# A change to a kernel

A Trainium2 kernel in Tile. Each change is traced through the code before it is run; then its result is given, and at the end why.

## The inputs

From the reference program:

~~~python
D_MODEL = 2048
BATCH = 1
SEQ = 512
DEPTH = 1
N_META = 16
CONV_W = D_MODEL // 2
N_CONV_GROUPS = 16
CONV_K = 3
RWKV_W = D_MODEL // 2
HEAD_N = 64
N_RWKV_HEADS = RWKV_W // HEAD_N
DECAY_LORA = 96
AAA_LORA = 96
GATE_LORA = 256
D_FF = 5632
FFN_K = 3
RMS_EPS = 1e-6
GN_EPS = 64e-5
DECAY_SCALE = math.exp(-0.5)
CONV_COLS = 3 * CONV_W
RWKV_COLS = 3 * RWKV_W + DECAY_LORA + AAA_LORA + GATE_LORA
IN_COLS = CONV_COLS + RWKV_COLS
kernel_name = "hymba_conv_rwkv7_hybrid_layer"
_drawn_inputs = setup_inputs
def setup_inputs(seed: int = 0) -> dict:
    key = jax.random.key(seed)
    ks = jax.random.split(key, 24)
    f32 = jnp.float32
    nrm = lambda k, shape, s: jax.random.normal(k, shape, f32) * s
    d = D_MODEL
    return {
        "x": nrm(ks[0], (BATCH, SEQ, d), 1.0),
        "meta_tokens": nrm(ks[1], (N_META, d), 1.0),
        "g_pre_mix": 1.0 + nrm(ks[2], (d,), 0.05),
        "w_in": nrm(ks[3], (d, IN_COLS), d ** -0.5),
        "conv_w": nrm(ks[4], (CONV_K, CONV_W), CONV_K ** -0.5),
        "mu_rwkv": jax.random.uniform(ks[5], (RWKV_COLS,), f32, 0.1, 0.9),
        "w_decay_up": nrm(ks[6], (DECAY_LORA, RWKV_W), 0.1 * DECAY_LORA ** -0.5),
        "w0": nrm(ks[7], (RWKV_W,), 0.5) - 0.5,
        "a_up": nrm(ks[8], (AAA_LORA, RWKV_W), 0.1 * AAA_LORA ** -0.5),
        "a0": nrm(ks[9], (RWKV_W,), 0.1),
        "g_up": nrm(ks[10], (GATE_LORA, RWKV_W), GATE_LORA ** -0.5),
        "k_k": 0.85 + nrm(ks[11], (RWKV_W,), 0.05),
        "k_a": 1.0 + nrm(ks[12], (RWKV_W,), 0.05),
        "r_k": nrm(ks[13], (N_RWKV_HEADS, HEAD_N), 0.1),
        "ln_x_w": 1.0 + nrm(ks[14], (RWKV_W,), 0.05),
        "ln_x_b": nrm(ks[15], (RWKV_W,), 0.02),
        "w_out": nrm(ks[16], (CONV_W + RWKV_W, d), (CONV_W + RWKV_W) ** -0.5),
        "g_post_mix": 1.0 + nrm(ks[17], (d,), 0.05),
        "g_pre_ffn": 1.0 + nrm(ks[18], (d,), 0.05),
        "w_gate_up": nrm(ks[19], (d, 2 * D_FF), d ** -0.5),
        "conv_ffn": nrm(ks[20], (FFN_K, D_FF), FFN_K ** -0.5),
        "w_down": nrm(ks[21], (D_FF, d), D_FF ** -0.5),
        "g_post_ffn": 1.0 + nrm(ks[22], (d,), 0.05),
    }
def setup_inputs(seed=0):
    import zlib
    import numpy as np
    out = dict(_drawn_inputs(seed))
    spreads = {}
    factors = {'w_decay_up': 8.0,
     'a_up': 3.415,
     'a0': 2.672,
     'k_k': 8.0,
     'ln_x_w': 3.116,
     'ln_x_b': 7.673}
    for name, (base, spread) in spreads.items():
        noise = np.random.default_rng([zlib.crc32(name.encode()), seed]).standard_normal(out[name].shape)
        drawn = base * np.exp(spread * noise) if base else spread * noise
        out[name] = __import__('jax').numpy.asarray(drawn.astype(out[name].dtype))
    for name, factor in factors.items():
        out[name] = (out[name] * factor).astype(out[name].dtype)
    return out
~~~

## The kernel

This version passes the check below. Parts that the changes do not touch are left out, as marked.

~~~python
import math
import concourse.bass as bass
import concourse.tile as tile
from concourse import mybir
F32 = mybir.dt.float32
F32R = mybir.dt.float32r
AF = mybir.ActivationFunctionType
ALU = mybir.AluOpType
AX = mybir.AxisListType
PSUM = bass.MemoryType.PSUM
DRAM = bass.MemoryType.DRAM
D = 2048
SEQ = 512
META = 16
L = SEQ + META
KT = D // 128
CW = 1024
NP = 8
C = 32
NC = 17
LP = NC * C
T0 = META - 2
TY = L - T0
FF = 5632
NF = FF // 128
GF = 4
NG = NF // GF
EPS = 1e-6
GN_EPS = 64e-5
DS = math.exp(-0.5)
COLS = {}
NCOL = 0
for _n, _w in (("g_pre", KT), ("mu", 28), ("w0", NP), ("a0", NP), ("k_k", NP), ("k_a", NP), ("r_k", NP),
               ("lnw", NP), ("lnb", NP), ("conv_w", 3 * NP), ("g_post", KT), ("g_ffn", KT),
               ("conv_ffn", 3 * NF), ("g_post_ffn", KT)):
    COLS[_n] = NCOL
    NCOL += _w
T_WD, T_AD, T_GD, T_K, T_R, T_V, T_CC, T_CH, T_CB = 0, 1, 2, 4, 12, 20, 28, 36, 44
# ... lines 39 to 51 stand in the diff
    nc = tc.nc
    V, S, G, PE, SP = nc.vector, nc.scalar, nc.gpsimd, nc.tensor, nc.sync
    from contextlib import ExitStack
    ctx = ExitStack()
    cp = ctx.enter_context(tc.tile_pool(name="cp", bufs=1))
    ap = ctx.enter_context(tc.tile_pool(name="ap", bufs=1))
    wp = ctx.enter_context(tc.tile_pool(name="wp", bufs=2))
    mp = ctx.enter_context(tc.tile_pool(name="mp", bufs=2, space=PSUM))
# ... lines 60 to 81 stand in the diff
        V.tensor_tensor(out=lo, in0=raw, in1=hi.bitcast(F32), op=ALU.subtract)
        return hi, lo
    def gemm(src, mov, spans, first=None, into=None, kept=None, parts=1):
        for ku in range(KT // 4):
            if kept is not None:
                hi, lo = kept[ku]
            else:
                hi, lo = wload(src[ku], into and into[ku]) if ku or first is None else first
            for k4 in range(4):
                k = ku * 4 + k4
                ws = slice(k4 * 128, k4 * 128 + 128)
                xh, xl = mov[k]
                for pi, (w, x) in enumerate(((hi, xh), (hi, xl), (lo, xh))):
                    for o, a, b in spans:
                        PE.matmul(o, w[:, ws], x[:, a:b], start=(k == 0 and pi == 0),
                                  stop=(k == KT - 1 and pi == 2))
                    if pi == 2 or parts == 3:
                        yield
    def run(g):
        for _ in g:
            pass
    def split(x, hi, lo, scale=None):
        if scale is None:
            S.copy(hi, x)
            V.tensor_tensor(out=lo, in0=x, in1=hi.bitcast(F32), op=ALU.subtract)
        else:
            S.activation(out=hi, in_=x, func=AF.Copy, scale=scale)
            V.scalar_tensor_tensor(out=lo, in0=x, scalar=scale, in1=hi.bitcast(F32), op0=ALU.mult, op1=ALU.subtract)
    def a_tiles(k, n):
        hi = ap.tile([128, L], F32R, name=f"ahi{k}")
        lo = ap.tile([128, L], F32R, name=f"alo{k}")
        return hi[:, :n], lo[:, :n]
    def rsqrt_guess(m, r, q):
        S.activation(out=r, in_=m, func=AF.Abs_reciprocal_sqrt)
        S.activation(out=q, in_=r, func=AF.Square)
        V.tensor_tensor(out=q, in0=m, in1=q, op=ALU.mult)
    def rms(ss, r, m, q, psp, tag, pb=2):
        n = r.shape[-1]
        ps = psp.tile([128, 512], F32, name="psn", tag=tag, bufs=pb)[:, :n]
        for i, x in enumerate(ss):
            PE.matmul(ps, ones, x, start=(i == 0), stop=(i == len(ss) - 1))
        V.tensor_scalar(out=m, in0=ps, scalar1=1.0 / D, scalar2=EPS, op0=ALU.mult, op1=ALU.add)
        rsqrt_guess(m, r, q)
        V.tensor_scalar(out=q, in0=q, scalar1=-0.5, scalar2=1.5, op0=ALU.mult, op1=ALU.add)
        V.tensor_tensor(out=r, in0=r, in1=q, op=ALU.mult)
    HL = ((0, 264), (264, 528))
# ... lines 128 to 133 stand in the diff
            G.memset(t, 0.0)
            SUV.append(t)
        AT = p1.tile([128, 2, NC, C], F32, name="AT")
        xs = []
        ss = []
        for k in range(KT):
            xr = p1.tile([128, LP], F32, name="krv"[k % 3], bufs=2)[:, :L]
            SP.dma_start(xr, I["xT"][k])
            if k == 1:
                SP.dma_start(par[:, KT:], I["par"][:, KT:])
                V.tensor_scalar(out=omu[:, :28], in0=par[:, COLS["mu"]:COLS["mu"] + 28], scalar1=-1.0, scalar2=1.0,
                                op0=ALU.mult, op1=ALU.add)
# ... lines 146 to 152 stand in the diff
            split(xr, hi, lo, pc("g_pre", k))
            xs.append((hi, lo))
            sq = p1.tile([128, LP], F32, name=("sg", "al", "t1", "t2", "t3", "Pi")[k if k < 2 else 2 + k % 4])[:, :L]
            S.activation(out=sq, in_=xr, func=AF.Square)
            if k < 2:
                ss.append(sq)
            else:
                (G, V)[k % 2].tensor_tensor(out=ss[k % 2], in0=ss[k % 2], in1=sq, op=ALU.add)
        norm1 = []
        def inproj(t, halves, into=None):
            ps = mp.tile([128, 2, 512], F32, name="mps")
            yield from gemm(I["w_in"][t], xs, [(ps[:, i, :b - a], a, b) for i, (a, b) in enumerate(halves)],
                            first if t == 0 else None, into, None, 1 if t in (T_WD, T_AD) else PARTS)
            return ps
        def evac(ps, t0, o, halves):
            rstd = norm1[0]
            if halves[0][1] - halves[0][0] == halves[1][1] - halves[1][0]:
                n = halves[0][1] - halves[0][0]
                a = halves[0][0]
                V.tensor_tensor(out=o[:, a - t0:a - t0 + 2 * n].rearrange("p (a b) -> p a b", a=2),
                                in0=ps[:, :, :n], in1=rstd[:, a:a + 2 * n].rearrange("p (a b) -> p a b", a=2),
                                op=ALU.mult)
            else:
                for i, (a, b) in enumerate(halves):
                    V.tensor_tensor(out=o[:, a - t0:b - t0], in0=ps[:, i, :b - a], in1=rstd[:, a:b], op=ALU.mult)
        def shift(ps, mi, o):
# ... lines 179 to 181 left out
            G.memset(zm[:, 0:1], 0.0)
            S.activation(out=zm[:, 1:], in_=z, func=AF.Copy, scale=pc("mu", mi))
            V.scalar_tensor_tensor(out=o, in0=z, scalar=omu[:, mi:mi + 1], in1=zm[:, :L], op0=ALU.mult, op1=ALU.add)
        def shifted(t, o):
            shift((yield from inproj(t, HL)), t, o)
        blkr = p1.tile([128, 128], F32R, name="blkr")
        V.tensor_copy(blkr, blk)
        def parts(x, hi, lo):
            split(x[:, :L], hi[:, :L], lo[:, :L])
            return hi, lo
        def blocksum(x):
            for a, b in HL:
                yield a, b, auxmm([(blkr, x[0]), (blkr, x[1])], a, b)
        def rtile(name):
            return p1.tile([128, LP], F32R, name=name)
        def auxmm(terms, a, b):
            ps = aux.tile([128, 512], F32, name="aux")
            for i, (w, x) in enumerate(terms):
                PE.matmul(ps[:, :b - a], w, x[:, a:b], start=(i == 0), stop=(i == len(terms) - 1))
# ... lines 201 to 203 left out
        def lora_in(t):
            if t == T_WD:
                wad = p1.tile(xr_shape, F32R, name="XR", bufs=2).rearrange("p a b c d -> p (a b c d)")
                wd, ad = inproj(t, HL), inproj(T_AD, HL, [
                    (wad[:, 1024 * i:1024 * i + 512], wad[:, 1024 * i + 512:1024 * i + 1024]) for i in range(KT // 4)])
                for _ in range(KT):
                    next(wd)
                    yield
                    if _ >= LAG:
                        next(ad)
                        yield
                for _ in range(max(0, LAG - LATE)):
                    next(ad)
                    yield
                ps0 = yield from wd
                rstd = p1.tile([128, L], F32, name="rstd")
                m, q = p1.tile([128, LP], F32, name="t1"), p1.tile([128, LP], F32, name="t2")
                for a, b in HL:
                    rms([x[:, a:b] for x in ss], rstd[:, a:b], m[:, a:b], q[:, a:b], aux, "aux")
                norm1.append(rstd)
# ... lines 224 to 228 left out
                S.activation(out=o, in_=o, func=AF.Tanh)
                split(o, *lox[0])
                o = tb[:, L:2 * L]
                shift((yield from ad), T_AD, o)
                split(o, *lox[1])
            else:
                o = p1.tile([128, 2 * C * C + C], F32, name="tb")[:, :L]
                yield from shifted(t, o)
                S.activation(out=o, in_=o, func=AF.Sigmoid)
                split(o, *lox[2 + t - T_GD])
        lsp = [[dp.tile([128, L], F32, name=f"l{n}{P}") for n in range(4)] for P in range(NP)]
        def lora(P, n):
# ... lines 241 to 243 left out
            raw, hi, lo = p1.tile([128, 256], F32, name="lr")[:, :m], w[:, :m], w[:, 512:512 + m]
            SP.dma_start(raw, I["lora"][P, :, 128 * n:128 * n + m])
            split(raw, hi, lo)
            terms = []
            for k in range(m // 128):
                x, ws = lox[n + k], slice(128 * k, 128 * k + 128)
                terms += [(hi[:, ws], x[0]), (hi[:, ws], x[1]), (lo[:, ws], x[0])]
            o = p1.tile([128, L], F32, name="lo")
            for a, b in HL:
                ps = auxmm(terms, a, b)
                if n < 2:
                    S.activation(out=o[:, a:b], in_=ps, func=AF.Sigmoid, bias=pc(("w0", "a0")[n], P))
# ... lines 256 to 268 left out
        def prep(P):
# ... lines 270 to 291 left out
            t1 = p1.tile([128, LP], F32, name="t1")
# ... lines 293 to 297 left out
            x = parts(t1, rtile("t3"), rtile("t2"))
            yield 0, PD1
            t2 = p1.tile([128, LP], F32, name="t2")
            for a, b, ps in blocksum(x):
                V.tensor_scalar(out=t2[:, a:b], in0=ps, scalar1=1e-24, scalar2=None, op0=ALU.max)
            t3 = p1.tile([128, LP], F32, name="t3")
# ... lines 304 to 318 left out
            br = p1.tile([128, LP], F32, name="t3")
            V.scalar_tensor_tensor(out=br[:, :L], in0=r[:, :L], scalar=pc("r_k", P), in1=k[:, :L], op0=ALU.mult, op1=ALU.mult)
            x = parts(br, rtile("t1"), rtile("t2"))
# ... lines 322 to 376 left out
        def inverse(s):
# ... lines 378 to 383 left out
            H = C // 2
            tb = p1.tile([128, 2 * C * C + C], F32, name="tb")[:NQ]
            bb, tt = tb[:, :C * C + C], tb[:, C * C:]
# ... lines 387 to 483 left out
        def head_norm(P, tags):
            def room(i, dtype=F32):
                return p1.tile([128, L if tags[i] == "lo" else LP], dtype, name=tags[i])
# ... lines 487 to 502 left out
            t1 = room(1)
# ... lines 504 to 506 left out
            t2 = room(2)
# ... lines 508 to 510 left out
            t3 = room(3)
# ... lines 512 to 515 left out
                bv = p1.tile([128, L], F32, name="lo")
# ... lines 517 to 519 left out
                g = p1.tile([128, L], F32, name="lo")
# ... lines 521 to 523 left out
            else:
                o = p1.tile([128, LP], F32, name="k", bufs=2)[:, T0:L]
                V.scalar_tensor_tensor(out=o, in0=yc[:, T0:], scalar=pc("lnb", P), in1=g[:, T0:], op0=ALU.add,
# ... lines 527 to 530 left out
        def conv(j):
            zc = p1.tile([128, TY + 2], F32, name="zm")
            evac((yield from inproj(T_CC + j, HC)), T0 - 2, zc, HC)
            zh = p1.tile([128, TY + 2], F32, name="z", bufs=2)
            evac((yield from inproj(T_CH + j, HC)), T0 - 2, zh, HC)
            G.tensor_tensor(out=zc, in0=zc, in1=zh, op=ALU.mult)
            HB = ((T0, T0 + 258), (T0 + 258, L))
            ps = yield from inproj(T_CB + j, HB)
            u = p1.tile([128, TY], F32, name="lo")
            S.activation(out=u, in_=zc[:, 0:TY], func=AF.Copy, scale=pc("conv_w", j))
            for i in (1, 2):
                V.scalar_tensor_tensor(out=u, in0=zc[:, i:i + TY], scalar=pc("conv_w", i * NP + j), in1=u,
                                       op0=ALU.mult, op1=ALU.add)
            zb = p1.tile([128, TY], F32, name="z", bufs=2)
            evac(ps, T0, zb, HB)
            G.tensor_tensor(out=u, in0=u, in1=zb, op=ALU.mult)
            if j < NP - 1:
                SP.dma_start(ysp[j], u)
# ... lines 549 to 553 left out
        def task(name, gen, after, rank):
            tasks.append([rank, name, gen, after, 0.0])
        loras = [("lora", i, n) for i in range(NP) for n in range(3)]
        for P in range(NP):
# ... lines 558 to 563 left out
            if p:
                task(("inv", s), inverse(s), [("prep", P)], 0)
                task(("ahead", s), ahead(s), [("inv", s)] + (loras if s == 0 else [("half", s - 1)]), 0)
# ... lines 567 to 569 left out
                else:
                    task(("last", 0), head_norm(P - 1, ("sg", "t1", "t2", "t3")), [("scan", s)], 2)
                    task(("last", 1), head_norm(P, ("al", "kk", "Pi", "lo")), [("scan", s)], 2)
# ... lines 573 to 579 left out
        held = None
        while tasks or any(fills) or cur:
# ... lines 582 to 585 left out
            if go:
# ... lines 587 to 591 left out
                try:
                    with tc.high_priority(offset=0 if new and t[1][0] in ("ahead", "scan") else HP):
                        cost, delay = next(t[2])
                    if t[1][0] == "scan" and ("half", t[1][1]) in st:
                        done["half", t[1][1]] = now
# ... lines 597 to 606 left out
            if cur is None:
                for q in fills:
                    if q and all(a in done for a in q[0][2]):
                        cur = q.pop(0)
                        break
            if cur is None:
                now = max(now + 0.1, min(t[4] for t in ready))
                continue
            try:
                next(cur[1])
                now += FC if cur[0][0] == "lorain" and cur[0][1] == 0 else FC / PARTS
            except StopIteration:
                done[cur[0]] = now + PO
                cur = None
        ys = []
        for i, k in enumerate(KORD):
            if k in ylast:
                yr = ylast[k]
            else:
                yr = p1.tile([128, LP], F32, name="rv"[i % 2], bufs=2)[:, :TY]
                SP.dma_start(yr, ysp[k])
# ... lines 628 to 692 stand in the diff
                mixed(ps, m, 0)
                last.append((ps, keep))
            n = 0
            res = iter(())
            for m, (ps, keep) in zip(range(KT - 3, KT), last):
                for _ in gemm(None, ys, half(ps, 1), kept=keep):
# ... lines 699 to 813 stand in the diff
    r = {}
    x = np.concatenate([A["meta_tokens"], A["x"][0]], axis=0)
    r["xT"] = x.T.reshape(KT, 128, L)
    def tiles(w):
        k, n = w.shape
        return w.reshape(k // 512, 4, 128, n // 128, 128).transpose(3, 0, 2, 1, 4).reshape(n // 128, k // 512, 128, 512)
    w = A["w_in"]
    o = 3 * CW
    def pad(a, n):
        return np.concatenate([a, np.zeros(a.shape[:-1] + (n - a.shape[-1],), a.dtype)], axis=-1)
    o3 = o + 3 * CW
    cols = [pad(w[:, o3:o3 + 96], 128), pad(w[:, o3 + 96:o3 + 192], 128), w[:, o3 + 192:o3 + 448],
            w[:, o + CW:o + 2 * CW], w[:, o:o + CW], w[:, o + 2 * CW:o + 3 * CW],
# ... lines 827 to 835 stand in the diff
    gup = A["g_up"].reshape(2, 128, NP, 128).transpose(2, 1, 0, 3).reshape(NP, 128, 256)
    r["lora"] = np.concatenate([up(A["w_decay_up"]), up(A["a_up"]), gup], axis=2)
    def col(v):
        return v.reshape(-1, 128).T
    mu = A["mu_rwkv"]
    mo = 3 * CW
    mus = [pad(mu[mo:mo + 96], 128), pad(mu[mo + 96:mo + 192], 128), mu[mo + 192:],
           mu[CW:2 * CW], mu[:CW], mu[2 * CW:3 * CW]]
    r["par"] = np.concatenate([col(v) for v in (
        A["g_pre_mix"], np.concatenate(mus), A["w0"], A["a0"], A["k_k"], A["k_a"], A["r_k"].reshape(-1), A["ln_x_w"],
        A["ln_x_b"], A["conv_w"].reshape(-1), A["g_post_mix"], A["g_pre_ffn"], A["conv_ffn"].reshape(-1),
        A["g_post_ffn"])], axis=1)
    f = np.float32
    pi = np.arange(128)[:, None]
    s = pi % 32
    t = np.arange(32)[None, :]
    isk = (pi // 32) % 2 == 0
    gm = np.concatenate([((s < t) & isk), s <= t], axis=1)
    am = s < t
    blk = (pi // 64) == (np.arange(128)[None, :] // 64)
    sm = np.broadcast_to((np.arange(LP) % C != 0)[None, :], (128, LP))
    r["cst"] = np.concatenate([np.ones((128, 128)), blk, gm, am, sm], axis=1).astype(f)
    return {k: np.ascontiguousarray(v) for k, v in r.items()}
def kernel(**inputs):
    import numpy as np
    import concourse.bacc as bacc
    from concourse.bass_utils import run_bass_kernel_spmd
    arrays = layout(np, inputs)
    nc = bacc.Bacc("TRN2", target_bir_lowering=False, num_devices=1, dynamic_dma_scratch_size=1024)
    I = {k: nc.dram_tensor(k + "_dram", v.shape, mybir.dt.from_np(v.dtype), kind="ExternalInput").ap()
         for k, v in arrays.items()}
    out = nc.dram_tensor("out_dram", (KT, 128, SEQ), F32, kind="ExternalOutput").ap()
    with tile.TileContext(nc, schedule_with_timeline_sim=True) as tc:
        hymba(tc, I, out)
    r = run_bass_kernel_spmd(nc, [{k + "_dram": v for k, v in arrays.items()}], core_ids=[0])
    got = np.asarray(r.results[0]["out_dram"])
    return np.ascontiguousarray(got.reshape(D, SEQ).T)[None]
~~~

## The check

Each version is built for the chip and then run in the instruction-level simulator with its race detector on. The run must end, and the outputs must be finite and agree with the reference within bounds. A version can fail by a data race, a semaphore race, a deadlock, NaN or inf, wrong values, a read of memory that it has not written, or a refusal by the build. The simulator fills memory that was never written with NaN and refuses most reads of bytes that still belong to an earlier tile. Tile gives a tile its slot at its first write; tiles of one tag take their slots in the order in which the code first writes them, while other ready work may be reordered; a deadlock over slots is found when the kernel is built.

## Change 1, to the kernel above

~~~diff
--- before.py
+++ after.py
@@ -39,13 +39,15 @@
 NT_IN = 52
 KORD = (0, 1, 2, 3, 4, 5, 6, 8, 9, 10, 11, 12, 13, 14, 15, 7)
 HP = 2000
+HW = 264
 D1, D2, D3, F3 = 1.8, 1.92, 2.05, 0.8
 NS, NSE, NDE, ND, SD = 3.0, 3.42, 8.0, 8.15, 19.28
 PD1, PD2, PD3 = 4.69, 14.27, 1.82
 ID, LD, PO, FC = 37.04, 4.5, 7.0, 0.68
 LAG, LATE = 7, 6
 PARTS = 3
-N1, N2, N5 = 9, 5, 20
+N1, N2 = 9, 5
+N5 = 20
 N4 = 2
 GSUMS = ((0, 4, 8), (0, 2, 4, 8, 10))
 def hymba(tc, I, out, ysp=None):
@@ -60,22 +62,17 @@
     dp = ctx.enter_context(tc.tile_pool(name="dp", bufs=1, space=DRAM))
     par = cp.tile([128, NCOL], F32, name="par")
     SP.dma_start(par[:, :KT], I["par"][:, :KT])
-    cst = cp.tile([128, 256 + 64 + 32 + LP], F32, name="cst")
+    ones = cp.tile([128, 128], F32, name="ones")
     z0 = cp.tile([128, 1], F32, name="z0")
     V.memset(z0, 0.0)
     S.activation(out=z0, in_=z0, func=AF.Copy, scale=1.0)
-    ones = cst[:, 0:128]
-    blk = cst[:, 128:256]
-    gmask = cst[:, 256:320]
-    amask = cst[:, 320:352]
-    smask = cst[:, 352:352 + LP]
     omu = cp.tile([128, 28 + NP], F32, name="omu")
     def pc(n, i):
         return par[:, COLS[n] + i:COLS[n] + i + 1]
     if ysp is None:
         ysp = dp.tile([KT, 128, TY], F32, name="ysp")
     def wload(src, into=None):
-        raw = wp.tile([128, 512], F32, name="raw", bufs=3)
+        raw = wp.tile([128, 2 * HW], F32, name="raw", bufs=3)[:, :512]
         SP.dma_start(raw, src)
         hi, lo = into or (wp.tile([128, 512], F32R, name="whi", bufs=3), wp.tile([128, 512], F32R, name="wlo", bufs=3))
         S.copy(hi, raw)
@@ -128,6 +125,11 @@
     HY = ((0, 258), (258, TY))
     with tc.tile_pool(name="p1", bufs=1) as p1, tc.tile_pool(name="aux", bufs=2, space=PSUM) as aux, \
             tc.tile_pool(name="st", bufs=2, space=PSUM) as stp, tc.manual_schedule(engines={mybir.EngineType.PE}):
+        cst = p1.tile([128, 128 + 64 + 32 + LP], F32, name="cst")
+        blk = cst[:, 0:128]
+        gmask = cst[:, 128:192]
+        amask = cst[:, 192:224]
+        smask = cst[:, 224:224 + LP]
         SUV = []
         for i in range(3):
             t = p1.tile([128, 2, 2, 64], F32, name=f"SUV{i}")
@@ -146,7 +148,8 @@
                 V.tensor_scalar(out=omu[:, 28:], in0=par[:, COLS["k_a"]:COLS["k_a"] + NP], scalar1=-1.0, scalar2=1.0,
                                 op0=ALU.mult, op1=ALU.add)
             if k == 2:
-                SP.dma_start(cst, I["cst"])
+                SP.dma_start(ones, I["cst"][:, :128])
+                SP.dma_start(cst, I["cst"][:, 128:])
             if k == 0:
                 first = wload(I["w_in"][0][0])
             hi, lo = a_tiles(k, L)
@@ -628,65 +631,72 @@
             hi, lo = a_tiles(i, TY)
             split(yr, hi, lo)
             ys.append((hi, lo))
-    with tc.tile_pool(name="p2", bufs=2) as p2, tc.tile_pool(name="ps2", bufs=1, space=PSUM) as ps2:
-        h = p2.tile([128, KT, TY], F32, name="h", bufs=1)
-        def squares(ss, x, m, n_last=1):
-            n = x.shape[-1]
-            sq = ss if m == 0 else p2.tile([128, TY], F32, name="sq")[:, :n]
-            S.activation(out=sq, in_=x, func=AF.Square)
-            if 0 < m < KT - n_last:
-                G.tensor_tensor(out=ss, in0=ss, in1=sq, op=ALU.add)
-            return sq
-        def halves(name):
-            return [p2.tile([128, b - a], F32, name=f"{name}{i}", bufs=1) for i, (a, b) in enumerate(HY)]
-        def rms2(ss, r, tag="d"):
+    with tc.tile_pool(name="p2", bufs=1) as p2, tc.tile_pool(name="ps2", bufs=1, space=PSUM) as ps2:
+        WB = {"R": 5, "H": 2, "O": 3}
+        h = p2.tile([128, KT, TY], F32, name="acc", bufs=1)
+        hsp = dp.tile([KT, 128, SEQ], F32, name="hsp")
+        def small(n=HW, dtype=F32):
+            return p2.tile([128, HW], dtype, name="q", bufs=8)[:, :n]
+        def wide(name="raw"):
+            if name == "raw":
+                return wp.tile([128, 2 * HW], F32, name="raw", bufs=3)
+            return p2.tile([128, 2 * HW], F32, name=name, bufs=1)
+        def big(tag, dtype=F32R):
+            return p2.tile([128, 1024], dtype, name=tag, bufs=WB[tag])
+        def rms2(ss, r):
             n = r.shape[-1]
-            m, q = (p2.tile([128, TY], F32, name="ta")[:, :n] for _ in range(2))
-            rms(ss, r, m, q, ps2, tag)
-        ss, r1, ss2, r2 = halves("ss"), halves("ra"), halves("sb"), halves("rb")
-        hs = [a_tiles(m, TY) for m in range(KT)]
+            rms(ss, r, small(n), small(n), ps2, "d")
+        def by_half(t):
+            return [t[:, i * HW:i * HW + b - a] for i, (a, b) in enumerate(HY)]
+        ss, r1 = by_half(wide("hxh")), by_half(wide("hxl"))
+        hs = [a_tiles(m, 2 * HW) for m in range(KT)]
+        WIN = ((0, 258), (256, TY))
         sq = [None, None]
         def mixed(ps, m, i):
             a, b = HY[i]
-            sq[i] = squares(ss[i], ps[i][:, :b - a], m)
-            S.activation(out=h[:, m, a:b], in_=ps[i][:, :b - a], func=AF.Copy, scale=pc("g_post", m))
-        def residual(i):
+            x = ps[i][:, :b - a]
+            sq[i] = ss[i] if m == 0 else small(b - a)
+            S.activation(out=sq[i], in_=x, func=AF.Square)
+            if 0 < m < KT - 1:
+                G.tensor_tensor(out=ss[i], in0=ss[i], in1=sq[i], op=ALU.add)
+            S.activation(out=h[:, m, a:b], in_=x, func=AF.Copy, scale=pc("g_post", m))
+        def wait_t4(tt, m):
+            return tt[:, 2, m, 0], tt[:, 2, m, 1]
+        def residual(i, tt):
             a, b = HY[i]
+            c, d = WIN[i]
             for m in range(KT):
-                xr = p2.tile([128, 264], F32, name="xr", bufs=12)[:, :b - a]
+                xr = small(b - a)
                 SP.dma_start(xr, I["xT"][m, :, T0 + a:T0 + b])
-                hm = p2.tile([128, 264], F32, name="xr", bufs=12)[:, :b - a]
+                hm = small(b - a)
                 V.tensor_tensor(out=hm, in0=h[:, m, a:b], in1=r1[i], op=ALU.mult)
                 G.tensor_tensor(out=h[:, m, a:b], in0=hm, in1=xr, op=ALU.add)
-                split(h[:, m, a:b], hs[m][0][:, a:b], hs[m][1][:, a:b], pc("g_ffn", m))
+                hi, lo = act(tt, m, i)
+                split(h[:, m, c:d], hi, lo, pc("g_ffn", m))
+                if i:
+                    SP.dma_start(hsp[m], h[:, m, 2:])
                 yield
+        def act(tt, m, i):
+            if i and m < KT // 2:
+                return [x[:, :258] for x in wait_t4(tt, m)]
+            return [x[:, i * HW:i * HW + 258] for x in hs[m]]
         def half(ps, i):
             a, b = HY[i]
             return [(ps[i][:, :b - a], a, b)]
-        def ups():
-            t = mp.tile([128, 2, 512], F32, name="mps")
-            return [t[:, i] for i in range(2)], ps2.tile([128, 512], F32, name="u", bufs=2)
-        def kept_weights():
-            return [(p2.tile([128, SEQ], F32R, name="hhi", bufs=8), p2.tile([128, SEQ], F32R, name="hlo", bufs=8))
-                    for _ in range(KT // 4)]
-        def products(f, ps, pu):
-            yield from gemm(I["w_gate"][f], hs, [half(ps, i)[0] for i in range(2)])
-            yield from gemm(I["w_up"][f], hs, [(pu, 2, TY)])
         for m in range(KT - 3):
             t = mp.tile([128, 2, 512], F32, name="mps")
             ps = [t[:, i] for i in range(2)]
             run(gemm(I["w_out"][m], ys, [half(ps, i)[0] for i in range(2)]))
             for i in range(2):
                 mixed(ps, m, i)
-        acc = p2.tile([128, KT, SEQ], F32R, name="acc", bufs=1)
+        kw = p2.tile([128, 3, 4, 2, 512], F32R, name="tt", bufs=1)
         with tc.manual_schedule(engines={mybir.EngineType.PE}):
             last = []
-            for m in range(KT - 3, KT):
-                if m == KT - 3:
-                    keep = kept_weights()
+            for n, m in enumerate(range(KT - 3, KT)):
+                keep = [(kw[:, n, ku, 0], kw[:, n, ku, 1]) for ku in range(KT // 4)]
+                if n == 0:
                     ps = [ps2.tile([128, 512], F32, name="u", bufs=2) for _ in range(2)]
                 else:
-                    keep = [tuple(acc[:, ((m - KT + 2) * 4 + ku) * 2 + j] for j in range(2)) for ku in range(KT // 4)]
                     t = mp.tile([128, 2, 512], F32, name="mps")
                     ps = [t[:, i] for i in range(2)]
                 run(gemm(I["w_out"][m], ys, half(ps, 0), into=keep))
@@ -699,115 +709,276 @@
                     n += 1
                     if n == N1:
                         rms2([ss[0], sq[0]], r1[0])
-                        res = residual(0)
+                        res = residual(0, None)
                     if n % 2 == 0:
                         next(res, None)
                 mixed(ps, m, 1)
             run(res)
-            f0 = ups()
-            keep = [kept_weights() for _ in range(2)]
+            tt = p2.tile([128, 3, KT // 2, 2, 260], F32R, name="tt", bufs=1)
+            rb = wide("rb")
+            rw = [rb[:, i * HW:i * HW + 258] for i in range(2)]
+            def load(src):
+                raw = big("R", F32)
+                SP.dma_start(raw, src)
+                return raw
+            def parted(raw, hi=None, lo=None):
+                hi, lo = hi or [big("H")], lo or [big("O")]
+                n = 1024 // len(hi)
+                for i, x in enumerate(hi):
+                    S.copy(x, raw[:, i * n:i * n + n])
+                n = 1024 // len(lo)
+                for i, x in enumerate(lo):
+                    hn = len(hi) * n // 1024
+                    hp = hi[0][:, i * n:i * n + n] if len(hi) == 1 else hi[i]
+                    V.tensor_tensor(out=x, in0=raw[:, i * n:i * n + n], in1=hp.bitcast(F32), op=ALU.subtract)
+                def at(parts, c):
+                    n = 1024 // len(parts)
+                    return parts[c // n][:, c % n:c % n + 128]
+                return lambda c: at(hi, c), lambda c: at(lo, c)
+            def standard(outs, w, m0, x, first, last):
+                for j in range(KT // 2):
+                    for pi, (p, q) in enumerate(((0, 0), (0, 1), (1, 0))):
+                        for o, i, c in outs:
+                            PE.matmul(o, w[p](128 * j), x(m0 + j, i)[q][:, c:258], start=(first and j == 0 and pi == 0),
+                                      stop=(last and j == KT // 2 - 1 and pi == 2))
+                    yield
+            def x_of(m, i):
+                return act(tt, m, i)
+            t = mp.tile([128, 2, 512], F32, name="mps")
+            u0 = ps2.tile([128, 512], F32, name="u", bufs=2)
+            f0 = [t[:, i, :258] for i in range(2)], [u0[:, i * 256:i * 256 + 256] for i in range(2)]
+            ws = []
+            for b in range(4):
+                raw = load(I["w_gu"][0, b])
+                two = lambda n: [wp.tile([128, 512], F32R, name=n, bufs=3) for _ in range(2)]
+                hi = None if b < 2 else [big("R")] if b == 2 else two("whi")
+                lo = None if b < 3 else two("wlo")
+                ws.append(parted(raw, hi, lo))
             res = iter(())
-            for i, ((a, b), (c, d)) in enumerate(zip(HY, ((2, 258), (258, TY)))):
-                gg = gemm(I["w_gate"][0], hs, half(f0[0], i), **{("into", "kept")[i]: keep[0]})
-                gu = gemm(I["w_up"][0], hs, [(f0[1][:, c - 2:d - 2], c, d)], **{("into", "kept")[i]: keep[1]})
-                for n, _ in enumerate(zip(gg, gu)):
-                    if i == 0 and n == N2:
-                        rms2([ss[1], sq[1]], r1[1])
-                        res = residual(1)
-                    next(res, None)
-                run(gu)
+            n = 0
+            for i in range(2):
+                for b in range(4):
+                    o = (f0[b // 2][i], i, 2 * (b // 2))
+                    for _ in standard([o], ws[b], KT // 2 * (b % 2), x_of, b % 2 == 0, b % 2 == 1):
+                        if i == 0 and n == N2:
+                            rms2([ss[1], sq[1]], r1[1])
+                            res = residual(1, tt)
+                        n += 1
+                        next(res, None)
                 run(res)
-            f1 = ups()
-            for n, _ in enumerate(products(1, *f1)):
-                for i, (a, b) in enumerate(HY):
+            H = KT // 2
+            def sums():
+                for j in range(H):
+                    g0, g1 = pc("g_ffn", j), pc("g_ffn", H + j)
+                    w = [slice(c, d) for c, d in WIN]
+                    b11 = small(258)
+                    S.activation(out=b11, in_=h[:, j, w[0]], func=AF.Copy, scale=g0)
+                    t1 = small(258)
+                    V.scalar_tensor_tensor(out=t1, in0=h[:, j, w[1]], scalar=g0, in1=b11, op0=ALU.mult,
+                                           op1=ALU.subtract)
+                    split(t1, *[x[:, HW:HW + 258] for x in hs[j]])
+                    yield
+                    t2 = small(258)
+                    V.scalar_tensor_tensor(out=t2, in0=h[:, H + j, w[1]], scalar=g1, in1=t1, op0=ALU.mult,
+                                           op1=ALU.subtract)
+                    split(t2, *[tt[:, 0, j, p, :258] for p in range(2)])
+                    yield
+                    t3 = small(258)
+                    G.tensor_tensor(out=t3, in0=t2, in1=b11, op=ALU.subtract)
+                    split(t3, *[tt[:, 1, j, p, :258] for p in range(2)])
+                    yield
+            def last_sum():
+                for j in range(H):
+                    t2 = small(258)
+                    V.tensor_tensor(out=t2, in0=tt[:, 0, j, 0, :258].bitcast(F32), in1=tt[:, 0, j, 1, :258].bitcast(F32),
+                                    op=ALU.add)
+                    t4 = small(258)
+                    V.scalar_tensor_tensor(out=t4, in0=h[:, H + j, 0:258], scalar=pc("g_ffn", H + j), in1=t2,
+                                           op0=ALU.mult, op1=ALU.subtract)
+                    split(t4, *[tt[:, 2, j, p, :258] for p in range(2)])
+            t = mp.tile([128, 2, 512], F32, name="mps")
+            f1 = [t[:, i, :258] for i in range(2)], [ps2.tile([128, 512], F32, name=n, bufs=2)[:, :256] for n in "ud"]
+            sb = [wide() for _ in range(2)]
+            n = 0
+            su = sums()
+            for b in range(4):
+                w = parted(load(I["w_gu"][1, b]))
+                outs = [(f1[b // 2][i], i, 2 * (b // 2)) for i in range(2)]
+                for _ in standard(outs, w, KT // 2 * (b % 2), x_of, b % 2 == 0, b % 2 == 1):
                     if n < KT:
-                        sq[i] = squares(ss2[i], h[:, n, a:b], n)
+                        for i, (c, d) in enumerate(HY):
+                            acc_, e = sb[n % 2], (G, V)[n % 2]
+                            x = acc_[:, c:d] if n < 2 else small(d - c)
+                            S.activation(out=x, in_=h[:, n, c:d], func=AF.Square)
+                            if n > 1:
+                                e.tensor_tensor(out=acc_[:, c:d], in0=acc_[:, c:d], in1=x, op=ALU.add)
                     if n == N5:
-                        rms2([ss2[i], sq[i]], r2[i])
-        hid = {}
-        def gateup(f):
-            ps, pu = f0 if f == 0 else f1 if f == 1 else ups()
-            if f > 1:
-                run(products(f, ps, pu))
-            zg = p2.tile([128, TY], F32, name="ta")
-            for i, (a, b) in enumerate(HY):
-                V.tensor_tensor(out=zg[:, a:b], in0=ps[i][:, :b - a], in1=r2[i], op=ALU.mult)
-            u = p2.tile([128, SEQ], F32, name="sq")
-            S.activation(out=u, in_=zg[:, 0:SEQ], func=AF.Copy, scale=pc("conv_ffn", f))
-            for i in (1, 2):
-                V.scalar_tensor_tensor(out=u, in0=zg[:, i:i + SEQ], scalar=pc("conv_ffn", i * NF + f), in1=u,
-                                       op0=ALU.mult, op1=ALU.add)
-            S.activation(out=u, in_=u, func=AF.Silu)
-            for i, (a, b) in enumerate(((2, 258), (258, TY))):
-                G.tensor_tensor(out=u[:, a - 2:b - 2], in0=u[:, a - 2:b - 2], in1=r2[i][:, 2 - 2 * i:], op=ALU.mult)
-            V.tensor_tensor(out=u, in0=u, in1=pu, op=ALU.mult)
-            hi = p2.tile([128, SEQ], F32R, name="hhi", bufs=8)
-            lo = p2.tile([128, SEQ], F32R, name="hlo", bufs=8)
-            split(u, hi, lo)
-            hid[f] = (hi, lo)
-        acc = p2.tile([128, KT, SEQ], F32, name="acc", bufs=1)
-        def down(g, a, b, after, keep=None, kept=None):
-            for m in range(KT):
-                hi, lo = kept[m] if kept else wload(I["w_down"][g, m], keep and keep[m])
-                pd = ps2.tile([128, 512], F32, name="u" if b - a < SEQ and m % 2 else "d", bufs=2)[:, :b - a]
-                for i in range(GF):
-                    xh, xl = hid[g * GF + i]
-                    ws = slice(i * 128, i * 128 + 128)
-                    for pi, (w, x) in enumerate(((hi, xh), (hi, xl), (lo, xh))):
-                        PE.matmul(pd, w[:, ws], x[:, a:b], start=(i == 0 and pi == 0), stop=(i == GF - 1 and pi == 2))
-                if g == 0:
-                    S.copy(acc[:, m, a:b], pd)
+                        for i, (c, d) in enumerate(HY):
+                            rms2([x[:, c:d] for x in sb], rb[:, i * HW + 2 * i:i * HW + 2 * i + d - c])
+                        V.tensor_copy(rb[:, HW:HW + 2], rb[:, 256:258])
+                    n += 1
+                    next(su, None)
+            hid = {}
+            def gated(f, zg, ups):
+                z3 = zg.rearrange("p (i t) -> p i t", i=2)
+                r3 = rb.rearrange("p (i t) -> p i t", i=2)
+                G.tensor_tensor(out=z3[:, :, :258], in0=z3[:, :, :258], in1=r3[:, :, :258], op=ALU.mult)
+                u = wide()
+                u3 = u[:, :SEQ].rearrange("p (i t) -> p i t", i=2)
+                S.activation(out=u3, in_=z3[:, :, 0:256], func=AF.Copy, scale=pc("conv_ffn", f))
+                for i in (1, 2):
+                    V.scalar_tensor_tensor(out=u3, in0=z3[:, :, i:i + 256], scalar=pc("conv_ffn", i * NF + f), in1=u3,
+                                           op0=ALU.mult, op1=ALU.add)
+                S.activation(out=u[:, :SEQ], in_=u[:, :SEQ], func=AF.Silu)
+                G.tensor_tensor(out=u3, in0=u3, in1=r3[:, :, 2:258], op=ALU.mult)
+                for i in range(2):
+                    V.tensor_tensor(out=u3[:, i], in0=u3[:, i], in1=ups[i], op=ALU.mult)
+                if f % GF < 3:
+                    hi, lo = (wp.tile([128, 512], F32R, name=n, bufs=3) for n in ("whi", "wlo"))
                 else:
-                    V.tensor_tensor(out=acc[:, m, a:b], in0=acc[:, m, a:b], in1=pd, op=ALU.add)
-                after(m)
-        for g in range(NG):
-            for i in range(GF):
-                gateup(g * GF + i)
-            if g:
-                down(g - 1, 0, SEQ, lambda m: None)
-        HS = SEQ // 2
-        keep = [a_tiles(m, SEQ) for m in range(KT)]
-        ss3, r3 = halves("ss"), halves("ra")
-        sqs = [None, None]
-        def square(i):
-            a, b = i * HS, i * HS + HS
-            def f(m):
-                if i == 0 and m == 2:
-                    V.tensor_scalar(out=z0, in0=acc[:, 0, 0:1], scalar1=0.0, scalar2=1.0, op0=ALU.mult, op1=ALU.add)
-                    S.activation(out=z0, in_=z0, func=AF.Abs_reciprocal_sqrt)
-                if m == 0:
-                    sqs[i] = [ss3[i][:, :HS]]
-                x = squares(ss3[i][:, :HS], acc[:, m, a:b], m, 1 + i)
-                if m >= KT - 1 - i:
-                    sqs[i].append(x)
-                S.activation(out=acc[:, m, a:b], in_=acc[:, m, a:b], func=AF.Copy, scale=pc("g_post_ffn", m))
-            return f
-        def finish(i, m, n):
-            a, b = i * HS, i * HS + HS
-            o = acc[:, m:m + n, a:b]
-            V.tensor_tensor(out=o, in0=o, in1=r3[i][:, :HS].unsqueeze(1).to_broadcast([128, n, HS]), op=ALU.mult)
-            e = G if m in GSUMS[i] else V
-            e.tensor_tensor(out=o, in0=o, in1=h[:, m:m + n, 2 + a:2 + b], op=ALU.add)
-        def store(i, m, n):
-            a, b = i * HS, i * HS + HS
-            SP.dma_start(out[m:m + n, :, a:b].rearrange("m p t -> p m t"), acc[:, m:m + n, a:b])
-        with tc.manual_schedule(engines={mybir.EngineType.PE}):
-            down(NG - 1, 0, HS, square(0), keep=keep)
-        with tc.manual_schedule(engines={mybir.EngineType.PE, mybir.EngineType.DVE}):
-            second = square(1)
-            def after(m):
-                second(m)
-                if m == N4:
-                    rms2(sqs[0], r3[0][:, :HS], "u")
-                if N4 < m <= N4 + 8:
-                    finish(0, 2 * (m - N4 - 1), 2)
-                    if (m - N4) % 2 == 0:
-                        store(0, 2 * (m - N4 - 2), 4)
-            down(NG - 1, HS, SEQ, after, kept=keep)
-            rms2(sqs[1], r3[1][:, :HS], "u")
-            for m in range(0, KT, 2):
-                finish(1, m, 2)
-                store(1, m, 2)
+                    hi, lo = (p2.tile([128, 2 * HW], F32R, name=n, bufs=1)[:, :SEQ] for n in ("hxh", "hxl"))
+                split(u[:, :SEQ], hi, lo)
+                hid[f] = (hi, lo)
+            def plain(f, ps, pu):
+                zg = wide()
+                for i in range(2):
+                    S.copy(zg[:, i * HW:i * HW + 258], ps[i])
+                gated(f, zg, pu)
+            plain(0, *f0)
+            plain(1, *f1)
+            last_sum()
+            X11 = [[x[:, :258] for x in hs[j]] for j in range(H)]
+            X21 = [[x[:, :258] for x in hs[H + j]] for j in range(H)]
+            X22 = [[x[:, HW:HW + 258] for x in hs[H + j]] for j in range(H)]
+            X1 = [[x[:, HW:HW + 258] for x in hs[j]] for j in range(H)]
+            X2, X3, X4 = ([[tt[:, n, j, p, :258] for p in range(2)] for j in range(H)] for n in range(3))
+            def seven(f):
+                a21, a22 = (load(I["w_gu"][f, b]) for b in (2, 3))
+                s1 = big("R", F32)
+                V.tensor_tensor(out=s1, in0=a21, in1=a22, op=ALU.add)
+                a11, a12 = (load(I["w_gu"][f, b]) for b in (0, 1))
+                pairs = [mp.tile([128, 2, 512], F32, name="mps") for _ in range(2)]
+                def product(raw, b, o=None):
+                    if o is None:
+                        o = ps2.tile([128, 512], F32, name="u", bufs=2)
+                    o = o[:, :258]
+                    hi, lo = parted(raw)
+                    for j in range(H):
+                        for q in range(2):
+                            PE.matmul(o, hi(128 * j), b[j][q], start=(j == 0 and q == 0), stop=False)
+                    for j in range(H):
+                        PE.matmul(o, lo(128 * j), b[j][0], start=False, stop=j == H - 1)
+                    return o
+                def kept(o):
+                    c = small(258)
+                    S.copy(c, o)
+                    return c
+                def plus(a, b, o=None, e=V):
+                    if o is None:
+                        o = small(258)
+                    e.tensor_tensor(out=o, in0=a, in1=b, op=ALU.add)
+                    return o
+                zg = wide()
+                m4 = kept(product(a22, X4))
+                m1 = kept(product(a11, X11, pairs[0][:, 0]))
+                m5 = kept(product(s1, X1, pairs[0][:, 1]))
+                s2, s3, s4 = a22, a11, s1
+                V.tensor_tensor(out=s2, in0=s1, in1=a11, op=ALU.subtract)
+                G.tensor_tensor(out=s3, in0=a11, in1=a21, op=ALU.subtract)
+                u2 = plus(product(s2, X2), m1)
+                plus(m4, u2, m4, G)
+                plus(m5, u2, m5, G)
+                V.tensor_tensor(out=s4, in0=a12, in1=s2, op=ALU.subtract)
+                plus(product(s4, X22, pairs[1][:, 0]), m5, zg[:, HW:HW + 258])
+                m7 = product(s3, X3, pairs[1][:, 1])
+                plus(m7, m4, m4)
+                plus(m7, m5, m5)
+                plus(product(a12, X21), m1, zg[:, :258])
+                gated(f, zg, (m4[:, 2:], m5[:, 2:]))
+            acc = p2.tile([128, KT, SEQ], F32, name="acc", bufs=1)
+            def down(g, a, b, after, ws):
+                for m in range(KT):
+                    if m % 2 == 0:
+                        w = ws(m // 2)
+                    pd = ps2.tile([128, 512], F32, name="u" if b - a < SEQ and m % 2 else "d", bufs=2)[:, :b - a]
+                    for i in range(GF):
+                        xs_ = hid[g * GF + i]
+                        for pi, (p, q) in enumerate(((0, 0), (0, 1), (1, 0))):
+                            PE.matmul(pd, w[p](512 * (m % 2) + 128 * i), xs_[q][:, a:b], start=(i == 0 and pi == 0),
+                                      stop=(i == GF - 1 and pi == 2))
+                    if g == 0:
+                        S.copy(acc[:, m, a:b], pd)
+                    else:
+                        V.tensor_tensor(out=acc[:, m, a:b], in0=acc[:, m, a:b], in1=pd, op=ALU.add)
+                    after(m)
+            for f in range(2, NF):
+                seven(f)
+                if f % GF == 0:
+                    g = f // GF - 1
+                    down(g, 0, SEQ, lambda m: None, lambda n: parted(load(I["w_down"][g, n])))
+            HS = SEQ // 2
+            wd = []
+            def last_w(n):
+                if n == len(wd):
+                    raw = load(I["w_down"][NG - 1, n])
+                    if n < 2:
+                        wd.append(parted(raw))
+                    else:
+                        two = [a_tiles(2 * n + i, SEQ) for i in range(2)]
+                        wd.append(parted(raw, *zip(*two)))
+                return wd[n]
+            halves = (HS, SEQ), (0, HS)
+            hl = p2.tile([128, KT, SEQ], F32, name="tt", bufs=1)
+            s3_, r3_ = wide(), wide()
+            ss3, r3 = ([t[:, i * HW:i * HW + HS] for i in range(2)] for t in (s3_, r3_))
+            sqs = [None, None]
+            def square(i):
+                a, b = halves[i]
+                def f(m):
+                    if i == 0 and m == 2:
+                        V.tensor_scalar(out=z0, in0=acc[:, 0, a:a + 1], scalar1=0.0, scalar2=1.0, op0=ALU.mult,
+                                        op1=ALU.add)
+                        S.activation(out=z0, in_=z0, func=AF.Abs_reciprocal_sqrt)
+                    if m == 0:
+                        sqs[i] = [ss3[i]]
+                    x = ss3[i] if m == 0 else small(HS)
+                    S.activation(out=x, in_=acc[:, m, a:b], func=AF.Square)
+                    if 0 < m < KT - 1 - i:
+                        G.tensor_tensor(out=ss3[i], in0=ss3[i], in1=x, op=ALU.add)
+                    if m >= KT - 1 - i:
+                        sqs[i].append(x)
+                    S.activation(out=acc[:, m, a:b], in_=acc[:, m, a:b], func=AF.Copy, scale=pc("g_post_ffn", m))
+                return f
+            def finish(i, m, n):
+                a, b = halves[i]
+                o = acc[:, m:m + n, a:b]
+                V.tensor_tensor(out=o, in0=o, in1=r3[i].unsqueeze(1).to_broadcast([128, n, HS]), op=ALU.mult)
+                e = G if m in GSUMS[i] else V
+                e.tensor_tensor(out=o, in0=o, in1=hl[:, m:m + n, a:b], op=ALU.add)
+            def store(i, m, n):
+                a, b = halves[i]
+                SP.dma_start(out[m:m + n, :, a:b].rearrange("m p t -> p m t"), acc[:, m:m + n, a:b])
+            def rms3(i):
+                n = HS
+                rms(sqs[i], r3[i], small(n), small(n), ps2, "u")
+            down(NG - 1, *halves[0], square(0), last_w)
+            for m in range(0, KT, 4):
+                SP.dma_start(hl[:, m:m + 4], hsp[m:m + 4].rearrange("m p t -> p m t"))
+            with tc.manual_schedule(engines={mybir.EngineType.DVE}):
+                second = square(1)
+                def after(m):
+                    second(m)
+                    if m == N4:
+                        rms3(0)
+                    if N4 < m <= N4 + 8:
+                        finish(0, 2 * (m - N4 - 1), 2)
+                        if (m - N4) % 2 == 0:
+                            store(0, 2 * (m - N4 - 2), 4)
+                down(NG - 1, *halves[1], after, last_w)
+                rms3(1)
+                for m in range(0, KT, 2):
+                    finish(1, m, 2)
+                    store(1, m, 2)
     ctx.close()
 def layout(np, inp):
     A = {k: np.asarray(v) for k, v in inp.items()}
@@ -827,9 +998,9 @@
             w[:, CW:2 * CW], w[:, 2 * CW:3 * CW], w[:, :CW]]
     r["w_in"] = tiles(np.concatenate(cols, axis=1))
     r["w_out"] = tiles(A["w_out"].reshape(KT, 128, D)[list(KORD)].reshape(D, D))
-    r["w_gate"] = tiles(A["w_gate_up"][:, :FF])
-    r["w_up"] = tiles(A["w_gate_up"][:, FF:])
-    r["w_down"] = A["w_down"].reshape(NG, GF, 128, KT, 128).transpose(0, 3, 2, 1, 4).reshape(NG, KT, 128, 512)
+    r["w_gu"] = A["w_gate_up"].reshape(2, KT // 2, 128, 2, NF, 128).transpose(4, 3, 0, 2, 1, 5).reshape(NF, 4, 128, 1024)
+    r["w_down"] = A["w_down"].reshape(NG, GF, 128, KT // 2, 2, 128).transpose(0, 3, 2, 4, 1, 5).reshape(
+        NG, KT // 2, 128, 1024)
     def up(w):
         w = w.reshape(-1, NP, 128).transpose(1, 0, 2)
         return np.concatenate([w, np.zeros((NP, 128 - w.shape[1], 128), w.dtype)], axis=1)
~~~

### Trace

1. Diff in order.
 - Constants: `HW = 264` is new.
 - `cst` moves to pool `p1` without its first 128 columns, and `ones` becomes its own `cp` tile.
 - `raw` becomes [128,528], sliced to 512.
 - `p2` gets tags `acc` (first `h`, later `acc`), `q` x8, `hxh`, `hxl`, `rb`, `tt` (`kw`, then `tt`, then `hl`), `R` x5, `H` x2, `O` x3. `hsp` is a DRAM tile.
 - Residual and squares are rewritten, the residual's split on two 258-wide windows.
 - f=0 and f=1 use ordinary products. f>=2 uses `seven(f)`.
 - `down` takes pairs of m. The last group runs half (256,512) first.
 - Layout: `w_gu` and `w_down` are regrouped to 1024 columns.

2. Constants block. `I["cst"]` is 128+128+64+32+544 = 896 wide, so `[:, 128:]` is 768, equal to 128+64+32+544. `blk`, `gmask`, `amask`, `smask` each shift by 128. After `p1` only `ones` is named, and it lives in `cp`. Closed.

3. Space in phase 2, bytes per partition.
 - `cp`: 304 columns give 1216, then 512 + 32 + 160 = 1920.
 - `ap`: 32 x 2112 = 67584.
 - `wp`: 3 x 2112 + 6 x 2048 = 18624.
 - `p2`: acc 16 x 514 x 4 = 32896; q 8448; hxh, hxl, rb 6336; tt max(49152, 49920, 32768) = 49920; R 20480; H 8192; O 12288. Sum 138560.
 - Total 226688. The Trainium skill's SBUF page gives 224 KiB active, 229376, less DMA scratch. The build sets that scratch to 1024, leaving about 228,200, a spare of about 1,500.
 - The usual 16 KiB carveout cannot be what applies here: the old phase 2 came to about 218.7 thousand bytes, above 208 KiB, and built. The sum fits, though narrowly. Phase 1 grows by 192 bytes; its total cannot be formed because lines are left out.

4. PSUM: `mp` 2 x 2 banks, `u` 2, `d` 2, which is 8. At f1, `u` holds `u0` and f1's first up half, and `d` holds the second. `rms2` at n=20 takes the other `d`, and its second call waits for the first's release by VectorE. No cycle.

5. Does `start=True` on `u0[:, 256:512]` damage `u0[:, 0:256]`? The i=0 group has ended by then. The PSUM page says only the bits clear and data stays. In f1 the two interleaved groups lie in different banks. Closed.

6. Last three `w_out` tiles. `kw` holds 3x4 hi/lo pairs. `sq[0]` of m=15 is read at n=9. `residual(0)` advances at n=10,12,...,40, so its 16 trips end before `mixed(ps,15,1)` writes `sq[1]`. The `hs` writes wait for `ys`, whose last reads are in m=15's second half. Could that block the 8 `q` slots? `xr` and `hm` are consumed by GpSimd's add into `h`, not by `split`, so `q` drains. Closed.

7. Windows (0,258) and (256,514). `residual(1)` needs `h[:, m, 256:258]`, final from `residual(0)`. Its split goes to `tt[:,2,m]` for m<8 and to `hs[m][264:522]` otherwise. `tt` takes the slot of `kw` after m=15's last matmul. At n=5 the generator starts; 27 trips remain in i=0 for 16 steps, and `run(res)` precedes i=1. `hsp[m]` gets columns 2:514, 512 wide.

8. f0 weights: R takes raw0, raw1, raw2, hi2, raw3 = 5. H 2, O 3, whi 2, wlo 2. Exactly full or below, and f1's H waits only for f0's matmuls, earlier on PE.

9. f1 side work: 32 trips, squares for n<16, sums 24 steps. One `sums` round with squares takes b11, t1, x, x, t2, x, x, t3 = 8 `q` tiles; the ninth waits until any of the eight is released, and b11's last reader is t3, earlier in order. `t1` goes to `hs[j][264:522]`, j<8, which nothing has read before as X12 sits in `tt[:,2]`. `rb`: 0:258, 266:522, and 264:266 copied from 256:258. Every column read is written.

10. Algebra. b = 2*(gate/up)+khalf from the transpose, so a11, a12 are gate and a21, a22 up. T1=B12-B11; T2=B22-T1; t3=T2-B11=B22-B12; t4=B21-T2, the negative of the usual T4, so m4=-P4. S2=S1-A11, S3=A11-A21, S4=A12-S2. u2=P1+P6; m5=U2+P5, and zg's second half adds P3 before P7 is added to m5. Then m4=U2+P7-P4 and m5=U2+P7+P5. First half P1+P2. All four blocks are right. `last_sum` overwrites `tt[:,2]` only after f1's reads, rebuilding T2 from hi+lo.

11. In-place s2, s3, s4: s2 overwrites a22 after its parting; s3 overwrites a11 after its parting and s2's read; s4 overwrites s1 after both. Each is a tracked overlap on one tile. GpSimd operands m4, u2, m5, z3, r3, a11, a21 are all SBUF; VectorE takes at most one PSUM input.

12. Slots of `whi`/`wlo`: hid[0..2] fill 3. `seven(4)` writes hid[4] before `down(0)` in the code. Does it lock? hid[4]'s copy waits for hid[0]'s last matmul in `down(0)`. Those matmuls follow `seven(4)`'s on PE and need only hid[0..3], R, H, O and `d`. None depends on hid[4]; `raw` holds just one blocked `u` of 3. ScalarE and VectorE are not in manual order here, so parting and evacuation go ahead. The same at f=8..40. hid[3] in `hxh`/`hxl` is rewritten at f=7, after `down(0)`. Closed.

13. `acc` takes the slot of `h` at `down(0)`; the last reads of `h`, in `last_sum` and the `hsp` stores, are earlier. Conv: output 256i+t reads window i at t, t+1, t+2. Correct.

14. Final group. wd[0], wd[1] hold H 2, O 2; n=2..7 use a_tiles 4..15, free after `seven(43)`. c = 512*(m%2)+128i matches the layout. `hl` loads from tracked `hsp` once `tt` is free. In the manual VectorE part, `rms3(0)` at m=2 uses `u` beside m=1's `u`, whose add comes earlier on VectorE. `sqs[0]` and `sqs[1]` hold at most three `q` tiles. No circular wait appears.

15. Forecast: no fault follows from the printed lines. The riskiest access is hid[4]'s write into a slot still owned by hid[0]; it closes because `down(0)` needs nothing from hid[4] and only PE is in manual order. The narrow SBUF spare is the remaining doubt. A pass is expected.

Verdict before the run: it passes the check (chance of passing: 77 in 100).

### Result

The version passed the check. It also gave the right result on a Trainium2 chip.

## Why change 1 passed

A near version deadlocked:

~~~text
DeadlockException: Deadlock detected!
Tile tt_27342 (needed by I-27704, InstDMACopy from kernel.py::961) is waiting for a slot of tag 'tt' (without tag= or offset=, a tile's tag is its name) of pool 'p2' (bufs=1); all of that tag's slots are held by tt_13780.
Tile R_14677 (needed by I-14680, InstTensorTensor from kernel.py::859) is waiting for a slot of tag 'R' (without tag= or offset=, a tile's tag is its name) of pool 'p2' (bufs=5); all of that tag's slots are held by R_14668, R_14670, R_14672, R_14674, R_14676.
If the tiles on a line above must be live at the same time, raise bufs= for their tag or give some of them another tag.
[cut]
~~~

From that version to this one (the hunks that bear on the fault; one other is left out):

~~~diff
--- before.py
+++ after.py
@@ -854,41 +854,46 @@
             X2, X3, X4 = ([[tt[:, n, j, p, :258] for p in range(2)] for j in range(H)] for n in range(3))
             def seven(f):
-                a21, a22, a11, a12 = (load(I["w_gu"][f, b]) for b in (2, 3, 0, 1))
-                s1, s2, s4 = (big("R", F32) for _ in range(3))
+                a21, a22 = (load(I["w_gu"][f, b]) for b in (2, 3))
+                s1 = big("R", F32)
                 V.tensor_tensor(out=s1, in0=a21, in1=a22, op=ALU.add)
-                V.tensor_tensor(out=s2, in0=s1, in1=a11, op=ALU.subtract)
-                s3 = a21
-                G.tensor_tensor(out=s3, in0=a11, in1=a21, op=ALU.subtract)
-                V.tensor_tensor(out=s4, in0=a12, in1=s2, op=ALU.subtract)
-                t = mp.tile([128, 2, 512], F32, name="mps")
-                x, y = t[:, 0, :258], t[:, 1, :258]
-                z = ps2.tile([128, 512], F32, name="u", bufs=2)[:, :258]
-                zg = wide()
-                def product(o, raw, b, first):
+                a11, a12 = (load(I["w_gu"][f, b]) for b in (0, 1))
+                pairs = [mp.tile([128, 2, 512], F32, name="mps") for _ in range(2)]
+                def product(raw, b, o=None):
+                    if o is None:
+                        o = ps2.tile([128, 512], F32, name="u", bufs=2)
+                    o = o[:, :258]
                     hi, lo = parted(raw)
                     for j in range(H):
                         for q in range(2):
-                            PE.matmul(o, hi(128 * j), b[j][q], start=(first and j == 0 and q == 0), stop=False)
+                            PE.matmul(o, hi(128 * j), b[j][q], start=(j == 0 and q == 0), stop=False)
                     for j in range(H):
                         PE.matmul(o, lo(128 * j), b[j][0], start=False, stop=j == H - 1)
+                    return o
                 def kept(o):
                     c = small(258)
                     S.copy(c, o)
                     return c
-                product(x, a11, X11, True)
-                m1 = kept(x)
-                product(y, s1, X1, True)
-                m5 = kept(y)
-                product(x, s2, X2, False)
-                u2 = kept(x)
-                product(y, s4, X22, False)
-                V.tensor_tensor(out=zg[:, HW:HW + 258], in0=u2, in1=y, op=ALU.add)
-                product(x, s3, X3, False)
-                c22 = small(258)
-                V.tensor_tensor(out=c22, in0=m5, in1=x, op=ALU.add)
-                product(z, a12, X21, True)
-                V.tensor_tensor(out=zg[:, :258], in0=m1, in1=z, op=ALU.add)
-                product(x, a22, X4, False)
-                gated(f, zg, (x[:, 2:], c22[:, 2:]))
+                def plus(a, b, o=None, e=V):
+                    if o is None:
+                        o = small(258)
+                    e.tensor_tensor(out=o, in0=a, in1=b, op=ALU.add)
+                    return o
+                zg = wide()
+                m4 = kept(product(a22, X4))
+                m1 = kept(product(a11, X11, pairs[0][:, 0]))
+                m5 = kept(product(s1, X1, pairs[0][:, 1]))
+                s2, s3, s4 = a22, a11, s1
+                V.tensor_tensor(out=s2, in0=s1, in1=a11, op=ALU.subtract)
+                G.tensor_tensor(out=s3, in0=a11, in1=a21, op=ALU.subtract)
+                u2 = plus(product(s2, X2), m1)
+                plus(m4, u2, m4, G)
+                plus(m5, u2, m5, G)
+                V.tensor_tensor(out=s4, in0=a12, in1=s2, op=ALU.subtract)
+                plus(product(s4, X22, pairs[1][:, 0]), m5, zg[:, HW:HW + 258])
+                m7 = product(s3, X3, pairs[1][:, 1])
+                plus(m7, m4, m4)
+                plus(m7, m5, m5)
+                plus(product(a12, X21), m1, zg[:, :258])
+                gated(f, zg, (m4[:, 2:], m5[:, 2:]))
             acc = p2.tile([128, KT, SEQ], F32, name="acc", bufs=1)
             def down(g, a, b, after, ws):
~~~

The tightest place is tag `R` in `seven(f)`: `WB = {"R": 5, "H": 2, "O": 3}`. Here `a21, a22`, `s1`, `a11, a12` make exactly five tiles. The differences ask for no sixth, because of `s2, s3, s4 = a22, a11, s1`. Each is written over a tile whose value is spent: `a22` after `m4 = kept(product(a22, X4))`, `a11` after its product and after `s2` has read it, `s1` after its product and after `s2`.

The near version had four loads plus `s1, s2, s4 = (big("R", F32) for _ in range(3))`, seven tiles. Its message shows R_14677 wanted by a TensorTensor while five `R` tiles are held. Line 859, counted from the hunk header at 854, is the write of `s2`, so the pair is `s2` against `a21`, `a22`, `a11`, `a12`, `s1`. None of the five can be released first: `s2` itself reads `s1` and `a11`, `s4` needs `a12` and `s2`, `a21` becomes `s3`, which is parted after `s2`, and `a22` is parted last, since the tiles of tags `H` and `O` take their slots in the order in which the code first writes them.

The `tt` line is likely a consequence, since `hl` waits for a `tt` that the blocked products still read. The deciding rule, five slots and a slot freed only after a tile's last accessor, comes from the code and the message.

The trace in hindsight. The forecast was right, but its support is incomplete. Steps 10 and 11 come nearest: they follow the in-place `s2`, `s3`, `s4` and their read order. Step 8 counts five `R` tiles only for f=0; no step counts the five in `seven(f)`, where the near version broke, and step 15 names hid[4]'s slot as the riskiest access. Recounted: 226688 bytes used, about 1,500 spare; 27 trips from n=5; eight `q` tiles in a `sums` round. The pass settles the narrow space sum, the unformed phase 1 total that rested on left-out lines, and the hid[4] wait of step 12.

To carry over. When a change forms sums or differences of loaded weights in a tag with few slots, count the loads and results live together in one call against `bufs`, and for each result written over an input check that the input's last reader comes earlier.
